# A change to a kernel

A Trainium2 kernel in raw Bass. Each change is traced through the code before it is run; then its result is given, and at the end why.

## The inputs

From the reference program:

~~~python
D_MODEL = 1024
BATCH = 1
SEQ = 256
DEPTH = 2
HEAD_DIM = 64
EPS = 1e-6
SWA_Q_HEADS = 8
SWA_KV_HEADS = 2
SWA_GROUP = SWA_Q_HEADS // SWA_KV_HEADS
WINDOW = 128
BLOCK = 128
SWA_WIDTH = SWA_Q_HEADS * HEAD_DIM
KV_WIDTH = SWA_KV_HEADS * HEAD_DIM
SSM_WIDTH = D_MODEL // 2
SSM_GROUP_CH = 16
SSM_GROUPS = SSM_WIDTH // SSM_GROUP_CH
SSM_STATE = 64
DT_MIN = 0.001
DT_MAX = 0.1
EVEN_IN = SWA_WIDTH + 2 * KV_WIDTH + SSM_WIDTH
EVEN_MIX = SWA_WIDTH + SSM_WIDTH
SB_HEADS = D_MODEL // HEAD_DIM
SB_WIDTH = SB_HEADS * HEAD_DIM
SB_BLOCK = 128
D_FF = -(-8 * D_MODEL // (3 * 256)) * 256
N_EVEN = (DEPTH + 1) // 2
N_ODD = DEPTH // 2
DEPTH_2 = 1
GLA_HEADS = 4
GLA_DK = 64
GLA_DV = 128
GLA_LOWRANK = 16
GLA_TAU = 16.0
GLA_CHUNK = 64
MOBA_HEADS = 8
MOBA_DH = 64
MOBA_BLOCK = 256
MOBA_TOPK = 3
MOBA_QCHUNK = 128
REL_BUCKETS = 32
REL_MAX_DIST = 128
MEM_LEN = 256
MEM_HEADS = 4
MEM_DH = 128
N_GROUPS = 4
EXPERTS_PER_GROUP = 8
N_EXPERTS = N_GROUPS * EXPERTS_PER_GROUP
def setup_inputs(seed=0):
    out = dict(first_inputs(seed))
    for name, value in second_inputs(seed + 1).items():
        if name != "x":
            out[name + "_2"] = value
    return out
def setup_inputs(seed=0):
    import zlib
    import numpy as np
    out = dict(_drawn_inputs(seed))
    spreads = {}
    factors = {'even_norm': 3.682,
     'q_norm': 5.761,
     'k_norm': 8.0,
     'sinks': 4.31,
     'ssm_a_re': 56.502,
     'ssm_c_im': 2.692,
     'ssm_b_glu': 8.0,
     'odd_norm': 2.729,
     'g_mem_2': 8.0,
     'g_mix_2': 3.109,
     'b_alpha_2': 3.601,
     'g_gla_head_2': 3.69,
     'g_cross_2': 8.0,
     'b_router_group_2': 28.896,
     'b_router_expert_2': 57.288,
     'g_final_2': 8.057,
     'g_moe_2': 8.0,
     'w_router_group_2': 2.77,
     'w_router_expert_2': 2.835}
    for name, (base, spread) in spreads.items():
        noise = np.random.default_rng([zlib.crc32(name.encode()), seed]).standard_normal(out[name].shape)
        drawn = base * np.exp(spread * noise) if base else spread * noise
        out[name] = __import__('jax').numpy.asarray(drawn.astype(out[name].dtype))
    for name, factor in factors.items():
        out[name] = (out[name] * factor).astype(out[name].dtype)
    return out
~~~

## The kernel

This version passes the check below. Parts that the changes do not touch are left out, as marked.

~~~python
from contextlib import ExitStack
import math
import numpy as np
import concourse.bass as bass
from concourse import mybir
F32 = mybir.dt.float32
F32R = mybir.dt.float32r
I32 = mybir.dt.int32
U32 = mybir.dt.uint32
ALU = mybir.AluOpType
ACT = mybir.ActivationFunctionType
AX = mybir.AxisListType
P = 128
T = 256
D = 1024
KT = D // P
# ... lines 17 to 19 left out
STATES, GROUP_CH = 64, 16
STATE_TILES = 16
CHUNK = 4
CHUNKS = T // CHUNK
# ... lines 24 to 31 left out
SLABS = 12
RING = 6
HI_SLABS = 4
PIECE = 2048
UNIT = 256
FFN_UNITS = D_FF // UNIT
# ... lines 38 to 51 left out
FIRST_PIECE = {}
# ... lines 53 to 61 left out
EXPERT_FREE = [None if slab == 7 else FIRST_PIECE["c_q"] + 2 if slab == 6 else FIRST_PIECE["mem_v"] + 2 if slab >= 8 else
               max(k for k in range(FIRST_PIECE["moe"]) if k % RING == slab) + 1 for slab in EXPERT_SLAB]
VA = ["v", "a"]
# ... lines 65 to 72 stand in the diff
                ("sb1_pt", VA * 4), ("sb1_o", VA)]
             + [("norm3", ["v"] * 4), ("norm4", ["v"] * 4),
                ("g_q", ["a"]), ("g_k", ["a"]), ("g_v", ["a"] * 2), ("g_r", ["a"] * 2), ("g_alr", ["v"]),
# ... lines 76 to 89 left out
ROW_NORM = {0: 0, 1: 8, 2: 16, 3: 24, 4: 32, 6: 40, 7: 48, 5: 56}
ROW_LOADS, MISC_LOADS = 17, 9
RESIDUAL_NO = {"even_out": 0, "ffn0": 1, "odd_out": 2, "ffn1": 3, "mix_out": 4, "c_out": 5, "moe": 6}
ROW_D, ROW_BGLU, ROW_BALPHA, ROW_QN, ROW_KN, ROW_ARE, ROW_AIM, ROWS = 64, 68, 72, 74, 75, 76, 92, 108
ROW_MOE, COLS = ROWS, ROWS + KT
# ... lines 95 to 106 left out
        self.engine, self.sem, self.count = engine, sem, 0
    def mark(self, instruction):
        self.count += 1
        instruction.then_inc(self.sem, 1)
        return self.count
    def done(self, instruction):
        self.engine.wait_ge(self.sem, self.mark(instruction))
def build(nc, a, out):
    with ExitStack() as ctx:
        def sb(name, shape, dt=F32):
            return ctx.enter_context(nc.sbuf_tensor(name, shape, dt))
# ... lines 118 to 121 left out
        def sem(name):
            return ctx.enter_context(nc.semaphore(name))
        ring_byte = next_byte()
        ring = sb("ring", [P, SLABS, PIECE])
        X = sb("X", [P, 2, D])
        XN = sb("XN", [P, 2, D])
        HT_byte = next_byte()
        HT = sb("HT", [P, KT, T])
        MT = sb("MT", [P, KT, T])
        ident = sb("ident", [P, P])
        cols = sb("cols", [P, COLS])
# ... lines 133 to 148 left out
        sm = sb("sm", [P, 160])
        ssm = sb("ssm", [P, 24, 16])
        ARENA = 16900
        arena_byte = next_byte()
        arena = sb("arena", [P, ARENA])
# ... lines 154 to 164 left out
        scr = at(8192, 16, T)
        uT = at(14848, 4, T)
        qkv = at(13312, 2, 768)
        W1T = at(0, 2, STATE_TILES, P)
        W2 = [arena[:, 4096 + 2560 * i:6656 + 2560 * i].rearrange("p (t d c) -> p t d c", d=CHUNK + 1, c=32) for i in range(2)]
        W3 = at(9216, STATE_TILES, P)
        Ec, Es = at(11264, STATE_TILES, CHUNKS), at(12288, STATE_TILES, CHUNKS)
        U4 = at(15872, STATE_TILES, CHUNKS)
        W1n = [ring[:, RING + i, :].rearrange("p (t j c) -> p t j c", j=CHUNK, c=32) for i in range(2)]
        braw = MT[:, 0:2, :]
        craw = MT[:, 2:4, :].rearrange("p a (b c) -> p a b c", c=STATES)
        Cc = [MT[:, 2 + i, :].rearrange("p (t c) -> p t c", c=GROUP_CH) for i in range(2)]
        zC = [MT[:, 4 + 2 * i:6 + 2 * i, :].rearrange("p a (b c) -> p (a b) c", c=P) for i in range(2)]
        decay = MT[:, 4:8, :].rearrange("p a (b c) -> p (a b) c", c=CHUNKS)
        parity = sm[:, 97:99]
        yT = XN[:, 0, :].rearrange("p (a b) -> p a b", a=4)
        G = [XN[:, i, :].rearrange("p (t c) -> p t c", c=CHUNKS) for i in range(2)]
        swa = ring[:, SLABS - 4:SLABS, :].rearrange("p a b -> p (a b)")
        S0, PT0 = (swa[:, 3072 * i:3072 * (i + 1)].rearrange("p (a b) -> p a b", a=8) for i in range(2))
        kdup = swa[:, 6144:6656].rearrange("p (a b c) -> p a b c", a=2, b=2)
        swa_qT = swa[:, 6656:7680].rearrange("p (a b) -> p a b", a=4)
        swa_kT = swa[:, 7680:8192].rearrange("p (a b) -> p a b", a=2)
# ... lines 187 to 192 stand in the diff
        oq, ok, ov = at(0, 8, T), at(2048, 8, T), at(4096, 2, D)
        S1, A1, R1 = at(6144, 8, 384), at(9216, 8, 384), at(12288, 8, 384)
        g_q, g_k, g_v, g_r = at(0, 2, T), at(512, 2, T), at(1024, 2, 512), at(2048, 2, 512)
# ... lines 196 to 227 left out
        ps = ctx.enter_context(nc.psum_tensor("ps", [P, 8, 512], F32))
        bias_dram = nc.dram_tensor("bias_rows", (8, P, 384), F32, kind="Internal").ap()
        loaded = [sem(f"slot{i}_loaded") for i in range(RING)]
# ... lines 231 to 233 left out
        x_loaded, mem_loaded = [sem("x_loaded_0"), sem("x_loaded_1")], sem("mem_loaded")
        rows_loaded, ssm_loaded, misc_loaded = sem("rows_loaded"), sem("ssm_loaded"), sem("misc_loaded")
# ... lines 236 to 240 left out
        ident_ready, consts_ready = sem("ident_ready"), sem("consts_ready")
        bank_full = sem("bank_full")
        emptied = {"v": sem("vector_emptied"), "a": sem("scalar_emptied")}
# ... lines 244 to 249 left out
        s_decay = sem("ssm_decay_ready")
        s_ops, s_pow, s_zc, s_cc = (sem("ssm_operands_zeroed"), sem("ssm_powers_ready"), sem("ssm_c_spread"),
                                    sem("ssm_c_turned"))
        s_w1 = {"v": sem("input_weights_re"), "g": sem("input_weights_im")}
        s_w2 = {"v": sem("output_weights_re"), "g": sem("output_weights_im")}
# ... lines 255 to 260 stand in the diff
        swa_qn = sem("swa_qk_normed")
        scored, expd, probs = sem("scores_ready"), sem("exp_ready"), sem("probs_ready")
# ... lines 263 to 282 left out
        v_order, a_order, g_order = sem("vector_order"), sem("scalar_order"), sem("gpsimd_order")
        def full_count(name, i):
            return TILE_NO[(name, i)] + 1
# ... lines 286 to 290 left out
        def open_tile(pe, name, i):
            n = TILE_NO[(name, i)]
            if n >= 4:
                pe.wait_ge(emptied[TILE_WHO[n - 4]], TILE_WHO[:n - 3].count(TILE_WHO[n - 4]))
            return bank(name, i)
        def full_tile(eng, name, i):
            eng.wait_ge(bank_full, full_count(name, i))
            return bank(name, i)
        def wait_emptied(eng, name, i):
            who, n = emptied_count(name, i)
            eng.wait_ge(emptied[who], n)
        def wait_all_emptied(eng, name):
            n = TILE_COUNT[name]
            for i in range(max(0, n - 2), n):
                wait_emptied(eng, name, i)
        def over_teams(eng, first, team, lower=None, peel=False):
# ... lines 307 to 326 left out
        def _(sp):
# ... lines 328 to 461 left out
            for tb in range(2):
                sp.wait_ge(fin, tb + 1)
                sp.dma_start(out[0, tb * P:(tb + 1) * P, :], XN[:, tb, :]).then_inc(out_stored, 16)
            sp.wait_ge(out_stored, 32)
        @block.gpsimd
        def _(pool):
            o = Order(pool, g_order)
            o.done(pool.memset(ident[:, :], 0.0))
            pool.affine_select(out=ident[:, :], in_=ident[:, :], compare_op=ALU.not_equal, fill=1.0, base=0,
                               pattern=[[-1, P]], channel_multiplier=1).then_inc(ident_ready, 1)
# ... lines 472 to 486 left out
            o.done(pool.affine_select(out=causal[:, :], in_=causal[:, :], compare_op=ALU.is_ge, fill=0, base=0,
                                      pattern=[[1, P]], channel_multiplier=-1))
            pool.memset(causal[0:GLA_CHUNK, GLA_CHUNK:P], 0)
            for c in (T - 1, 383):
# ... lines 491 to 505 stand in the diff
            pool.wait_ge(g_order, c)
            pool.nop().then_inc(s_ops, 1)
            pool.wait_ge(g_order, o.count)
            pool.nop().then_inc(s_ops, 1)
# ... lines 510 to 516 left out
            pool.wait_ge(g_order, o.count)
            for g in range(2):
                n, c = slice(64 * g, 64 * g + 64), slice(16 * g, 16 * g + 16)
# ... lines 520 to 525 stand in the diff
            pool.wait_ge(g_order, o.count)
            for g in range(2):
                n, c = slice(64 * g, 64 * g + 64), slice(16 * g, 16 * g + 16)
# ... lines 529 to 539 stand in the diff
            o.done(pool.memset(bias_row[:, 383:384], NEG))
            pool.dma_start(bias_dram, bias_row[:, :].unsqueeze(1).to_broadcast([8, P, 384])).then_inc(bias_stored, 16)
            hd = qkv[:, :, 0:640].rearrange("p b (h d) -> p b h d", d=64)
# ... lines 543 to 552 left out
            pool.nop().then_inc(swa_qn, 1)
            pool.dma_start(moe_gain, a["g_moe_2"][0].rearrange("(p k) -> p k", k=KT)).then_inc(moe_gain_loaded, 16)
            pool.wait_ge(bias_stored, 16)
            pool.wait_ge(bank_full, full_count("norm4", 3))
# ... lines 557 to 560 left out
            pool.wait_ge(bank_full, full_count("g_oT", 1))
# ... lines 562 to 567 left out
            pool.iota(slot_no, [[0, TEAM], [1, SLOTS]], base=0, channel_multiplier=0,
                      allow_small_or_imprecise_dtypes=True).then_inc(moe_consts, 1)
            pool.dma_start(gfin, a["g_final_2"].partition_broadcast(P)).then_inc(gfin_loaded, 16)
        @block.scalar
        def _(act):
# ... lines 573 to 579 left out
            def norm_sq(n, src):
                for tb in range(2):
# ... lines 582 to 587 left out
                    act.activation(XN[:, tb, :], src[:, tb, :], ACT.Square, scale=1.0 / 32,
                                   accum_out=ms[:, 2 * n + tb:2 * n + tb + 1]).then_inc(mean_sq, 1)
            def norm_columns(n, dst=HT):
                for i in (1, 3):
                    b = full_tile(act, f"norm{n}", i)
                    for kk in range(2):
                        kt = 2 * i + kk
                        ins = act.activation(dst[:, kt, :], b[:, kk * T:(kk + 1) * T], ACT.Copy,
                                             scale=cols[:, ROW_NORM[n] + kt:ROW_NORM[n] + kt + 1])
                    ins.then_inc(emptied["a"], 1)
            def empty(name, i, dst, rearr=None, scale=1.0, n=512):
                b = full_tile(act, name, i)[:, 0:n]
                if rearr:
                    b = b.rearrange("p (a b) -> p a b", a=rearr)
                act.activation(dst, b, ACT.Copy, scale=scale).then_inc(emptied["a"], 1)
            def softmax_exp(name, S, heads, spans, scale=1.0):
                act.wait_ge(scored, ATT[name] + 1)
                for k, (c0, c1) in enumerate(spans):
                    for h in range(heads):
                        i = k * heads + h
                        ins = act.activation(S[:, h, c0:c1], S[:, h, c0:c1], ACT.Exp, bias=sm[:, 16 + i:17 + i],
                                             scale=scale, accum_out=sm[:, 32 + i:33 + i])
# ... lines 610 to 613 left out
            def norm_columns_split(n, hi=HT_hi):
                for i in (1, 3):
                    b = full_tile(act, f"norm{n}", i)
                    for kk in range(2):
                        kt = 2 * i + kk
                        ins = act.activation(hi[:, kt, :], b[:, kk * T:(kk + 1) * T], ACT.Copy,
                                             scale=cols[:, ROW_NORM[n] + kt:ROW_NORM[n] + kt + 1])
                    ins.then_inc(ht_hi, 1)
            def piece_hi_part(name, n, it=None):
# ... lines 623 to 625 left out
                act.wait_ge(loaded[k % RING], turn if it is None else it * (16 * LOOP_PIECES // RING) + turn)
# ... lines 627 to 629 left out
                act.activation(piece_hi[:, h % HI_SLABS, :], ring[:, k % RING, :], ACT.Copy).then_inc(hi_made, 1)
            def glu(layer):
                base = layer * FFN_UNITS
                def unit(u, pieces, it=None):
                    act.wait_ge(gu_full, base + u + 1 if it is None else it * 4 + (base + u + 1))
                    act.activation(GE[:, u % 2, :], ps[:, 2 * (u % 2), :], ACT.Exp, scale=-1.0).then_inc(gate_exp, 1)
# ... lines 636 to 645 left out
            act.activation(dt_rows.rearrange("j (g n) -> j g n", g=2), log_dt.unsqueeze(2).to_broadcast([16, 2, STATES]),
                           ACT.Exp).then_inc(s_dt, 1)
            act.wait_ge(s_th, 1)
            act.activation(ssm[:, 9, :], ssm[:, 3, :], ACT.Exp, scale=float(CHUNK))
            act.activation(ssm[:, 4, :], ssm[:, 3, :], ACT.Exp).then_inc(s_decay, 1)
# ... lines 651 to 672 stand in the diff
                for j in range(CHUNK):
                    o.mark(act.activation(W3.rearrange("p (i r) c -> p r i c", r=4)[32 * j:32 * j + 32, r, :, 32 * j:P],
                                          b[32 * r:32 * r + 32, :, 0:P - 32 * j], ACT.Copy))
# ... lines 676 to 701 stand in the diff
            act.wait_ge(s_bneg, 1)
            for i in range(2):
                b = full_tile(act, "glu", i)
                for f in range(2):
                    ins = act.activation(scr[:, 8 + 2 * i + f, :], b[:, f * T:(f + 1) * T], ACT.Exp, scale=-1.0,
                                         bias=ssm[:, 20, 2 * i + f:2 * i + f + 1])
                ins.then_inc(emptied["a"], 1)
# ... lines 709 to 729 left out
            for half in range(2):
# ... lines 731 to 734 left out
                act.activation(A1, A1, ACT.Ln, bias=one[:, 0:1]).then_inc(expd, 1)
# ... lines 736 to 855 left out
        def _(pe):
# ... lines 857 to 892 left out
            def token_major(name, count, src=HT, first=0):
                for i in range(first, first + count):
                    w = piece(FIRST_PIECE[name] + i, 8)
                    b = open_tile(pe, name, i)
                    for tb in range(2):
                        for kt in range(KT):
                            ins = pe.matmul(b[:, tb * 256:(tb + 1) * 256], src[:, kt, tb * P:(tb + 1) * P], w[:, kt, :],
                                            start=(kt == 0), stop=(kt == KT - 1))
                            if i > first and tb == kt == 0:
                                ins.then_inc(piece_used, 1)
                    ins.then_inc(bank_full, 1)
                pe.wait_ge(bank_full, full_count(name, first + count - 1))
                pe.nop().then_inc(piece_used, 1)
# ... lines 906 to 965 left out
            def glu(layer, peel=3):
# ... lines 967 to 1003 left out
                pe.nop().then_inc(piece_used, 1)
            def scores(name, q, k, heads=range(8)):
                for h in heads:
                    b = open_tile(pe, name + "_s", h)
                    pe.matmul(b[:, 0:T], q(h)[:, P:T], k(h)[:, 0:T], start=True, stop=True)
                    pe.matmul(b[:, T:384], q(h)[:, 0:P], k(h)[:, 0:P], start=True, stop=True).then_inc(bank_full, 1)
            def turn_probs(name, S, ready, heads=range(8)):
                pe.wait_ge(ready[0], ready[1])
                for h in heads:
# ... lines 1013 to 1015 left out
                    ins.then_inc(bank_full, 1)
            def weighted_values(name, PT, v):
                for t in range(2):
# ... lines 1019 to 1026 left out
                    ins.then_inc(bank_full, 1)
                wait_all_emptied(pe, name + "_o")
            pe.wait_ge(ident_ready, 1)
            pe.wait_ge(rows_loaded, 16 * ROW_LOADS)
            pe.transpose(open_tile(pe, "cols", 0)[:, 0:ROWS], rows[:, :], ident[0:ROWS, 0:ROWS])
            pe.wait_ge(s_dt, 1)
            pe.transpose(bank("cols", 0)[:, P:P + 16], dt_rows, ident[0:16, 0:16]).then_inc(bank_full, 1)
            norm(0)
            feature_major("u", 2)
            pe.wait_ge(s_zc, 1)
            for i in range(2):
                b = open_tile(pe, "ssm_c", i)
# ... lines 1039 to 1062 stand in the diff
            for t in range(STATE_TILES):
                r, i = t % 4, t // 4
                for part in range(2):
                    ins = pe.matmul(b[32 * r:32 * r + 32, i * P:(i + 1) * P], W1n[part][:, t, CHUNK - 1, :],
# ... lines 1067 to 1072 stand in the diff
                for t in range(8 * half, 8 * half + 8):
                    o = ps[:, 4 + half, CHUNKS * (t % 8):CHUNKS * (t % 8 + 1)]
                    pe.matmul(o, W3[:, t, :], U4[:, t, :], start=True, stop=False, skip_group_check=True)
# ... lines 1076 to 1078 left out
                ins.then_inc(s_y, 1)
            pe.wait_ge(swa_qn, 1)
            for i in range(2):
                b = open_tile(pe, "swa_qT", i)
# ... lines 1083 to 1086 left out
                ins.then_inc(bank_full, 1)
            b = open_tile(pe, "swa_kT", 0)
            for kv in range(2):
                for tb in range(2):
                    ins = pe.transpose(b[:, kv * T + tb * P:kv * T + (tb + 1) * P], kdup[:, tb, kv, :], ident[:, :])
            ins.then_inc(bank_full, 1)
            wait_all_emptied(pe, "swa_qT")
# ... lines 1094 to 1100 stand in the diff
            output_part("even_out_a", range(2), 0, 4)
            for i in range(2):
                pe.wait_ge(s_mixin, i + 1)
# ... lines 1104 to 1376 left out
        def _(ve):
# ... lines 1378 to 1400 left out
            def empty(name, i, dst, rearr=None, scale=None, n=512):
                b = full_tile(ve, name, i)[:, 0:n]
                if rearr:
                    b = b.rearrange("p (a b) -> p a b", a=rearr)
                if scale is None:
                    ve.tensor_copy(dst, b).then_inc(emptied["v"], 1)
                else:
                    ve.tensor_scalar(dst, b, scale, None, ALU.mult).then_inc(emptied["v"], 1)
# ... lines 1409 to 1449 left out
            def norm_columns_split(n, hi=HT_hi, lo=HT_lo):
                for i in range(4):
# ... lines 1452 to 1464 left out
                    ins.then_inc(emptied["v"], 1)
            def piece_lo_part(name, n, it=None):
# ... lines 1467 to 1469 left out
                ve.tensor_tensor(piece_lo[k % RING][:, :], ring[:, k % RING, :],
                                 piece_hi[:, h % HI_SLABS, :].bitcast(F32), ALU.subtract).then_inc(split, 1)
            def glu(layer):
                base = layer * FFN_UNITS
                def unit(u, pieces, it=None):
# ... lines 1475 to 1490 left out
                    ve.tensor_tensor(HB_lo[:, buf, :], H, HB_hi[:, buf, :].bitcast(F32), ALU.subtract).then_inc(hidden, 1)
# ... lines 1492 to 1494 left out
                with ve.Fori(0, (FFN_UNITS - 3) // LOOP_UNITS) as it:
                    for u in range(1, 1 + LOOP_UNITS):
# ... lines 1497 to 1502 stand in the diff
            ve.tensor_copy(cols[:, 0:ROWS], b[:, 0:ROWS]).then_inc(emptied["v"], 1)
            ve.wait_ge(emptied["v"], 1)
            are, aim = cols[:, ROW_ARE:ROW_ARE + 16], cols[:, ROW_AIM:ROW_AIM + 16]
            K = lambda i: ssm[:, i, :]
            o.mark(ve.tensor_scalar(cols[:, ROW_QN:ROW_QN + 1], cols[:, ROW_QN:ROW_QN + 1], 0.125, None, ALU.mult))
            ve.tensor_scalar(ssm[:, 20, 0:4], cols[:, ROW_BGLU:ROW_BGLU + 4], -1.0, None, ALU.mult).then_inc(s_bneg, 1)
            o.mark(ve.tensor_tensor(K(3), are, K(1), ALU.mult))
            o.done(ve.tensor_tensor(K(2), aim, K(1), ALU.mult))
            magic = 1.5 * 2.0 ** 23
# ... lines 1512 to 1515 left out
            o.done(ve.tensor_scalar(K(9), K(9), magic, None, ALU.subtract))
            for c in (c1, c2, c3):
                o.done(ve.scalar_tensor_tensor(K(2), K(9), -c, K(2), ALU.mult, ALU.add))
            o.done(ve.tensor_scalar(K(5), K(2), 3.1415925, -3.1415925, ALU.min, ALU.max))
# ... lines 1520 to 1525 stand in the diff
            o.mark(ve.tensor_tensor(K(10), mag, cos, ALU.mult))
            o.done(ve.tensor_tensor(K(11), mag, sin, ALU.mult))
            lam = [[p[:, :, d] for p in pow_l] for d in range(CHUNK)]
            for p, k in zip(pow_l, (10, 11)):
                o.mark(ve.tensor_copy(p[:, :, 0], K(k)))
            ve.wait_ge(v_order, o.count)
            def product(out, x, y):
# ... lines 1533 to 1535 left out
                ve.wait_ge(v_order, o.count)
# ... lines 1537 to 1556 left out
            ve.wait_ge(v_order, o.count)
            small = lambda v: v[:, :, 0:CHUNK - 1]
            of_w = lambda k: K(k).unsqueeze(2).to_broadcast([P, STATE_TILES, CHUNK - 1])
            back = [p[:, :, CHUNK - 2::-1] for p in pow_w]
            for out_, sign, (x, y) in ((0, ALU.subtract, (14, 15)), (1, ALU.add, (15, 14))):
                o.mark(ve.tensor_tensor(small(pow_t[0]), small(pow_l[0]), of_w(x), ALU.mult))
# ... lines 1563 to 1574 stand in the diff
            ve.wait_ge(b_loaded, 32)
            ve.wait_ge(s_ops, 1)
            ve.wait_ge(bank_full, full_count("norm0", 3))
# ... lines 1578 to 1580 left out
            ve.wait_ge(v_order, o.count)
            for g in range(2):
                n, c = slice(64 * g, 64 * g + 64), slice(16 * g, 16 * g + 16)
# ... lines 1584 to 1589 stand in the diff
                    n, c = slice(64 * g, 64 * g + 64), slice(16 * g, 16 * g + 16)
                    ve.tensor_scalar(Cc[i][n], b[n, :, c], sign, None, ALU.mult)
                ve.tensor_scalar(W2[i][:, :, 0, :], b, sign, None, ALU.mult).then_inc(emptied["v"], 1)
            wait_emptied(ve, "ssm_c", 1)
            ve.nop().then_inc(s_cc, 1)
            for i in range(2):
                o.mark(ve.tensor_tensor(vtmp[i], per_j(Cc[i]), per_c(pow_l[i]), ALU.mult))
            ve.wait_ge(v_order, o.count)
            for g in range(2):
                n, c = slice(64 * g, 64 * g + 64), slice(16 * g, 16 * g + 16)
# ... lines 1600 to 1632 stand in the diff
                ec, es = hs(Ec), hs(Es)
                vre, vim = ps[:, 4 + half, :], ps[:, 6 + half, :]
                ve.wait_ge(s_v, half + 1)
                for d, x, y in ((p0, vre, ec), (p1, vim, es), (p2, vim, ec), (p3, vre, es)):
                    o.mark(ve.tensor_tensor(d, x, y, ALU.mult))
                ve.wait_ge(v_order, o.count)
                o.mark(ve.tensor_tensor(p0, p0, p1, ALU.add))
                o.done(ve.tensor_tensor(p2, p2, p3, ALU.subtract))
                for g_, d in zip(G, (p0, p2)):
                    o.mark(ve.tensor_tensor_scan(hs(g_), hs(decay), d, 0.0, ALU.mult, ALU.add))
                ve.wait_ge(v_order, o.count)
# ... lines 1644 to 1685 stand in the diff
            for i in range(2):
                e = scr[:, 8 + 2 * i:10 + 2 * i, :]
# ... lines 1688 to 1690 left out
                ve.tensor_tensor(MT[:, 4 + 2 * i:6 + 2 * i, :], e, y[:, 2 * i:2 * i + 2, :], ALU.mult).then_inc(s_mixin, 1)
# ... lines 1692 to 1710 left out
            flat = lambda v: v.rearrange("p a b -> p (a b)")
            for half in range(2):
                name = f"sb{half}"
                masked_scores(name, S1, lambda h: [(0, 384, mask_sb[:, :])])
                ve.nop().then_inc(scored, 1)
# ... lines 1716 to 2030 left out
~~~

## The check

Each version is built for the chip and then run in the instruction-level simulator with its race detector on. The run must end, and the outputs must be finite and agree with the reference within bounds. A version can fail by a data race, a semaphore race, a deadlock, NaN or inf, wrong values, a read of memory that it has not written, or a refusal by the build. The simulator fills memory that was never written with NaN and refuses most reads of bytes that still belong to an earlier tile.

## Change 1, to the kernel above

~~~diff
--- before.py
+++ after.py
@@ -65,8 +65,8 @@
 ATTENTION = [("_s", ["v"] * 8), ("_pt", VA * 4), ("_o", ["v", "a"])]
 def attention_tiles(name):
     return [(name + part, who) for part, who in ATTENTION]
-TILE_PLAN = ([("cols", ["v"]), ("norm0", VA * 2), ("u", ["a"] * 2), ("ssm_c", ["v"] * 2), ("kv", ["a"]),
-              ("ssm_w", ["a"] * 8), ("q", ["a"] * 2), ("ssm_k", ["a"]), ("swa_qT", VA), ("swa_kT", ["v"]),
+TILE_PLAN = ([("cols", ["v"]), ("norm0", VA * 2), ("u", ["a"] * 2), ("ssm_c", ["v"] * 2), ("ssm_w", ["a"] * 8),
+              ("kv", ["a"]), ("q", ["a"]), ("ssm_k", ["a"]), ("q", ["a"]), ("swa_qT", ["a"] * 2), ("swa_kT", ["v"]),
               ("swa_s", ["v"] * 8)]
              + [("glu", ["a"] * 2), ("swa_pt", VA * 4), ("swa_o", VA), ("norm1", ["v"] * 4), ("norm2", ["v"] * 4), ("odd_q0", VA), ("odd_k0", VA), ("sb0_s", ["v"] * 8), ("odd_v0", VA),
                 ("odd_q1", VA), ("odd_k1", VA), ("sb0_pt", VA * 4), ("sb0_o", VA), ("sb1_s", ["v"] * 8), ("odd_v1", VA),
@@ -187,6 +187,8 @@
         turned = [swa[:, 1024 * i:1024 * (i + 1)].rearrange("p (t c) -> p t c", c=CHUNKS) for i in range(4)]
         Xs = [swa[:, 4096 + 1024 * i:5120 + 1024 * i].rearrange("p (t c) -> p t c", c=CHUNKS) for i in range(2)]
         wtmp = [swa[:, 4096 + 1024 * i:5120 + 1024 * i].rearrange("p (t j c) -> p t j c", j=CHUNK, c=GROUP_CH) for i in range(2)]
+        chunk_no = swa[:, 8064:8128]
+        half_pi = sm[:, 99:100]
         pow_w = [swa[:, 7680 + 64 * i:7744 + 64 * i].rearrange("p (t j) -> p t j", j=CHUNK) for i in range(2)]
         pow_l = [swa[:, 7808 + 64 * i:7872 + 64 * i].rearrange("p (t j) -> p t j", j=CHUNK) for i in range(2)]
         pow_t = [swa[:, 7936 + 64 * i:8000 + 64 * i].rearrange("p (t j) -> p t j", j=CHUNK) for i in range(2)]
@@ -255,6 +257,8 @@
         s_w3, s_u4, s_dec = sem("chunk_weights_ready"), sem("chunked_inputs_ready"), sem("chunk_decay_ready")
         s_v, s_x, s_y = sem("chunk_inputs_full"), sem("chunk_states_ready"), sem("chunk_outputs_full")
         s_yc = sem("outputs_moved_by_scalar")
+        s_par, s_u4v = sem("group_parity_ready"), sem("chunked_inputs_by_vector")
+        s_ph, s_tab = sem("chunk_phases_ready"), sem("rotation_table_ready")
         swa_sq, swa_r = sem("swa_squares_ready"), sem("swa_roots_ready")
         s_gel, s_gele, s_yT = sem("gelu_arg_ready"), sem("gelu_exp_ready"), sem("gelu_ready")
         s_bneg, s_mixin = sem("glu_bias_ready"), sem("ssm_out_ready")
@@ -491,15 +495,19 @@
                 pool.memset(scan_heads[:, c:c + 1], 0.0)
             for c in range(0, T, GLA_CHUNK):
                 pool.memset(scan_chunks[:, c:c + 1], 0.0)
+            pool.iota(chunk_no, [[1, CHUNKS]], base=0, channel_multiplier=0, allow_small_or_imprecise_dtypes=True)
             pool.iota(iota8[:, :], [[1, 8]], base=0, channel_multiplier=0,
                       allow_small_or_imprecise_dtypes=True).then_inc(consts_ready, 1)
+            o.mark(pool.memset(ring[:, RING, :], 0.0))
+            o.mark(pool.memset(ring[:, RING + 1, :], 0.0))
+            for tb in range(2):
+                pool.wait_ge(x_loaded[tb], 16)
+            pool.wait_ge(rows_loaded, 16 * ROW_LOADS)
             for i, name in enumerate(("ssm_b_re", "ssm_b_im")):
                 pool.dma_start(braw[:, i, :].rearrange("p (j c) -> p j c", c=GROUP_CH),
                                a[name][0].rearrange("(j g) n c -> (g n) j c", g=2)).then_inc(b_loaded, 16)
             for i, name in enumerate(("ssm_c_re", "ssm_c_im")):
                 pool.dma_start(craw[:, i], a[name][0].rearrange("(i g) c n -> (g c) i n", g=8)).then_inc(ssm_loaded, 16)
-            o.mark(pool.memset(ring[:, RING, :], 0.0))
-            o.mark(pool.memset(ring[:, RING + 1, :], 0.0))
             for w in W2:
                 c = o.mark(pool.memset(w[:, :, 1:, :], 0.0))
             o.mark(pool.memset(W3, 0.0))
@@ -520,6 +528,11 @@
                 o.mark(pool.tensor_tensor(W1n[1][n, :, :, c], wtmp[0][n], wtmp[1][n], ALU.add))
             pool.wait_ge(g_order, o.count)
             pool.nop().then_inc(s_w1["g"], 1)
+            pool.wait_ge(s_decay, 1)
+            pool.wait_ge(bank_full, full_count("ssm_c", 1))
+            o.done(pool.tensor_copy(decay, ssm[:, 9, :].unsqueeze(2).to_broadcast([P, STATE_TILES, CHUNKS])))
+            o.done(pool.memset(decay[:, :, 0:1], 0.0))
+            pool.nop().then_inc(s_dec, 1)
             pool.wait_ge(s_cc, 1)
             for t, x, y in zip(wtmp, (1, 0), (0, 1)):
                 o.mark(pool.tensor_tensor(t, per_j(Cc[x]), per_c(pow_l[y]), ALU.mult))
@@ -529,11 +542,6 @@
                 o.mark(pool.tensor_tensor(W2[1][n, :, 1:, c], wtmp[0][n], wtmp[1][n], ALU.subtract))
             pool.wait_ge(g_order, o.count)
             pool.nop().then_inc(s_w2["g"], 1)
-            pool.wait_ge(s_decay, 1)
-            pool.wait_ge(bank_full, full_count("ssm_c", 1))
-            o.done(pool.tensor_copy(decay, ssm[:, 9, :].unsqueeze(2).to_broadcast([P, STATE_TILES, CHUNKS])))
-            o.done(pool.memset(decay[:, :, 0:1], 0.0))
-            pool.nop().then_inc(s_dec, 1)
             pool.wait_ge(misc_loaded, 16 * MISC_LOADS)
             for b, lo, hi in bucket_ranges():
                 pool.tensor_copy(bias_row[:, T - 1 - hi:T - lo], relT[:, b:b + 1].to_broadcast([8, hi - lo + 1]))
@@ -651,22 +659,49 @@
             act.activation(ssm[:, 7, :], ssm[:, 5, :], ACT.Sin)
             act.activation(ssm[:, 8, :], ssm[:, 6, :], ACT.Sin).then_inc(s_trig, 1)
             norm_columns(0)
-            for i in range(2):
-                empty("u", i, uT[:, 2 * i:2 * i + 2, :], 2)
-            wait_emptied(act, "u", 1)
             by_chunk = lambda v, r, j: v.rearrange("p i (c j) -> p j i c", j=CHUNK)[32 * r:32 * r + 32, j]
             by_tile = lambda v, r, j: v.rearrange("p (i r) c -> p r i c", r=4)[32 * j:32 * j + 32, r]
-            for r in range(4):
-                for j in range(CHUNK):
-                    o.mark(act.activation(by_tile(U4, r, j), by_chunk(uT, r, j), ACT.Copy))
+            def chunked_inputs(half, js):
+                for r in range(4):
+                    for j in js:
+                        o.mark(act.activation(by_tile(U4[:, 8 * half:8 * half + 8, :], r, j),
+                                              by_chunk(uT[:, 2 * half:2 * half + 2, :], r, j), ACT.Copy))
+            def input_weights(tiles):
+                for i in tiles:
+                    part, g = i // 2 % 2, 2 * (i // 4) + i % 2
+                    b = full_tile(act, "ssm_w", i).rearrange("p (a b) -> p a b", a=4)
+                    act.activation(W1T[:, part, 4 * g:4 * g + 4, :], b, ACT.Copy).then_inc(emptied["a"], 1)
+            act.wait_ge(s_ph, 1)
+            act.activation(Es, Es, ACT.Sin, scale=-2 * 3.1415925)
+            act.activation(Ec, Ec, ACT.Sin, scale=-2 * 3.1415925, bias=half_pi).then_inc(s_tab, 1)
+            empty("u", 0, uT[:, 0:2, :], 2)
+            act.wait_ge(ssm_loaded, 32)
+            act.wait_ge(s_par, 1)
+            for i in range(2):
+                for g in range(2):
+                    ins = act.activation(zC[i][:, :, 64 * g:64 * g + 64], craw[:, i], ACT.Copy, scale=parity[:, g:g + 1])
+            ins.then_inc(s_zc, 1)
+            wait_emptied(act, "u", 0)
+            chunked_inputs(0, range(CHUNK))
             act.wait_ge(a_order, o.count)
             act.nop().then_inc(s_u4, 1)
+            empty("u", 1, uT[:, 2:4, :], 2)
+            input_weights(range(4))
+            wait_emptied(act, "u", 1)
+            chunked_inputs(1, range(2))
+            act.wait_ge(a_order, o.count)
+            act.nop().then_inc(s_u4, 1)
+            input_weights(range(4, 8))
             empty("kv", 0, qkv[:, :, 512:768], 2)
-            for i in range(8):
-                b = full_tile(act, "ssm_w", i).rearrange("p (a b) -> p a b", a=4)
-                act.activation(W1T[:, i // 4, 4 * (i % 4):4 * (i % 4) + 4, :], b, ACT.Copy).then_inc(emptied["a"], 1)
-            for i in range(2):
-                empty("q", i, qkv[:, :, 256 * i:256 * i + 256], 2)
+            empty("q", 0, qkv[:, :, 0:256], 2)
+            wait_emptied(act, "q", 0)
+            squares = HT[:, :, :].rearrange("p a b -> p (a b)")
+            def head_squares(heads):
+                for tb in range(2):
+                    for h in heads:
+                        o.mark(act.activation(squares[:, 640 * tb + 64 * h:640 * tb + 64 * h + 64],
+                                              qkv[:, tb, 64 * h:64 * h + 64], ACT.Square, scale=0.125,
+                                              accum_out=sm[:, 100 + 10 * tb + h:101 + 10 * tb + h]))
             b = full_tile(act, "ssm_k", 0).rearrange("p (i c) -> p i c", i=4)
             act.wait_ge(s_ops, 2)
             for r in range(4):
@@ -676,26 +711,25 @@
             act.wait_ge(a_order, o.count)
             act.nop().then_inc(s_w3, 1)
             act.nop().then_inc(emptied["a"], 1)
+            empty("q", 1, qkv[:, :, 256:512], 2)
             wait_emptied(act, "q", 1)
-            act.wait_ge(bank_full, full_count("q", 1))
-            squares = HT[:, :, :].rearrange("p a b -> p (a b)")
-            for tb in range(2):
-                for h in range(10):
-                    o.mark(act.activation(squares[:, 640 * tb + 64 * h:640 * tb + 64 * h + 64], qkv[:, tb, 64 * h:64 * h + 64], ACT.Square, scale=0.125,
-                                          accum_out=sm[:, 100 + 10 * tb + h:101 + 10 * tb + h]))
+            head_squares(range(10))
             act.wait_ge(a_order, o.count)
             act.nop().then_inc(swa_sq, 1)
             for half in range(2):
                 act.wait_ge(s_y, half + 1)
                 b = ps[:, 4 + half, :].rearrange("p (t c) -> p t c", c=CHUNKS)
-                for j in range(2 * half, CHUNK):
+                for j in range(2):
                     for r in range(4):
                         o.mark(act.activation(by_chunk(yT[:, 2 * half:2 * half + 2, :], r, j), by_tile(b, r, j), ACT.Copy))
-            act.wait_ge(a_order, o.count)
-            act.nop().then_inc(s_yc, 1)
-            act.wait_ge(s_gel, 1)
-            act.activation(scr[:, 4:8, :], scr[:, 0:4, :], ACT.Exp, scale=-1.0).then_inc(s_gele, 1)
-            empty("swa_qT", 1, swa_qT[:, 2:4, :], 2, scale=cols[:, ROW_QN:ROW_QN + 1])
+                act.wait_ge(a_order, o.count)
+                act.nop().then_inc(s_yc, 1)
+            for i in range(2):
+                empty("swa_qT", i, swa_qT[:, 2 * i:2 * i + 2, :], 2, scale=cols[:, ROW_QN:ROW_QN + 1])
+            for half in range(2):
+                act.wait_ge(s_gel, half + 1)
+                act.activation(scr[:, 4 + 2 * half:6 + 2 * half, :], scr[:, 2 * half:2 * half + 2, :], ACT.Exp,
+                               scale=-1.0).then_inc(s_gele, 1)
             act.wait_ge(scored, 1)
             act.activation(sm[:, 48:64], sm[:, 64:80], ACT.Exp)
             softmax_exp("swa", S0, 8, ((0, T), (T, 384))).then_inc(expd, 1)
@@ -1039,24 +1073,29 @@
                 for jq in range(4):
                     ins = pe.transpose(b[:, jq * P:(jq + 1) * P], zC[i][:, jq, :], ident[:, :])
                 ins.then_inc(bank_full, 1)
-            token_major("kv", 1)
             for i in range(8):
-                pe.wait_ge(s_w1["v" if i < 4 else "g"], 1)
+                part, g = i // 2 % 2, 2 * (i // 4) + i % 2
+                pe.wait_ge(s_w1["g" if part else "v"], 1)
                 b = open_tile(pe, "ssm_w", i)
                 for r in range(4):
                     ins = pe.transpose(b[:, r * P:(r + 1) * P],
-                                       W1n[i // 4][:, 4 * (i % 4) + r, :, :].rearrange("p j c -> p (j c)"), ident[:, :])
+                                       W1n[part][:, 4 * g + r, :, :].rearrange("p j c -> p (j c)"), ident[:, :])
                 ins.then_inc(bank_full, 1)
-            token_major("q", 1)
-            pe.wait_ge(s_u4, 1)
-            wait_all_emptied(pe, "ssm_w")
-            for half in range(2):
+            def chunk_inputs(half):
                 for t in range(8 * half, 8 * half + 8):
                     c = slice(CHUNKS * (t % 8), CHUNKS * (t % 8 + 1))
                     for i in range(2):
                         ins = pe.matmul(ps[:, 4 + 2 * i + half, c], W1T[:, i, t, :], U4[:, t, :], start=True, stop=True)
                 ins.then_inc(s_v, 1)
-            token_major("q", 1, first=1)
+            pe.wait_ge(s_u4, 1)
+            wait_emptied(pe, "ssm_w", 3)
+            chunk_inputs(0)
+            token_major("kv", 1)
+            wait_all_emptied(pe, "ssm_w")
+            pe.wait_ge(s_u4, 2)
+            pe.wait_ge(s_u4v, 1)
+            chunk_inputs(1)
+            token_major("q", 1)
             pe.wait_ge(s_w2["v"], 1)
             pe.wait_ge(s_w2["g"], 1)
             b = open_tile(pe, "ssm_k", 0)
@@ -1067,6 +1106,7 @@
                                     W2[part][:, t, 0:CHUNK, :].rearrange("p d c -> p (d c)"), start=(part == 0),
                                     stop=(part == 1), skip_group_check=True)
             ins.then_inc(bank_full, 1)
+            token_major("q", 1, first=1)
             pe.wait_ge(s_w3, 1)
             for half in range(2):
                 pe.wait_ge(s_x, half + 1)
@@ -1094,7 +1134,7 @@
             wait_emptied(pe, "swa_kT", 0)
             scores("swa", lambda h: swa_qT[64 * (h % 2):64 * (h % 2) + 64, h // 2, :],
                    lambda h: swa_kT[64 * (h % 2):64 * (h % 2) + 64, h // 4, :])
-            pe.wait_ge(s_yT, 1)
+            pe.wait_ge(s_yT, 2)
             feature_major("glu", 1, uT, 4)
             turn_probs("swa", S0, (probs, 1))
             weighted_values("swa", PT0, lambda h, kb: qkv[:, kb, 640 + 64 * (h // 4):704 + 64 * (h // 4)])
@@ -1497,6 +1537,9 @@
                         unit(u, (3 * u + 4, 3 * u + 5, 3 * u + 6), it)
                 unit(FFN_UNITS - 2, (3 * FFN_UNITS - 2, 3 * FFN_UNITS - 1))
                 unit(FFN_UNITS - 1, ())
+            ve.wait_ge(ident_ready, 1)
+            ve.memset(half_pi, math.pi / 2)
+            ve.tensor_reduce(parity, ident.rearrange("p (a b c) -> p b a c", a=4, b=2), AX.XY, ALU.add).then_inc(s_par, 1)
             norm(0, X)
             b = full_tile(ve, "cols", 0)
             ve.tensor_copy(ssm[:, 1, :], b[:, P:P + 16])
@@ -1520,6 +1563,14 @@
             o.done(ve.scalar_tensor_tensor(K(6), K(5), -1.0, K(5), ALU.mult, ALU.max))
             ve.tensor_scalar(K(6), K(6), -1.0, math.pi / 2, ALU.mult, ALU.add).then_inc(s_th, 1)
             norm_columns(0)
+            ve.wait_ge(consts_ready, 1)
+            o.done(ve.tensor_scalar(K(22), K(2), CHUNK / (2 * math.pi), None, ALU.mult))
+            o.done(ve.tensor_tensor(Es, K(22).unsqueeze(2).to_broadcast([P, STATE_TILES, CHUNKS]),
+                                    chunk_no.unsqueeze(1).to_broadcast([P, STATE_TILES, CHUNKS]), ALU.mult))
+            whole = lambda v: v.rearrange("p t c -> p (t c)")
+            o.done(ve.tensor_scalar(whole(Ec), whole(Es), 1.0, magic, ALU.mult, ALU.add))
+            o.done(ve.scalar_tensor_tensor(whole(Es), whole(Ec), magic, whole(Es), ALU.subtract, ALU.subtract))
+            ve.scalar_tensor_tensor(whole(Ec), whole(Es), -1.0, whole(Es), ALU.mult, ALU.max).then_inc(s_ph, 1)
             ve.wait_ge(s_trig, 1)
             ve.wait_ge(s_decay, 1)
             mag, sin, cos = K(4), K(7), K(8)
@@ -1563,12 +1614,6 @@
                 o.done(ve.tensor_tensor(small(pow_t[1]), small(pow_l[1]), of_w(y), ALU.mult))
                 o.done(ve.tensor_tensor(back[out_], small(pow_t[0]), small(pow_t[1]), sign))
             ve.nop().then_inc(s_pow, 1)
-            o.done(ve.tensor_reduce(parity, ident.rearrange("p (a b c) -> p b a c", a=4, b=2), AX.XY, ALU.add))
-            ve.wait_ge(ssm_loaded, 32)
-            for i in range(2):
-                for g in range(2):
-                    ins = ve.tensor_scalar(zC[i][:, :, 64 * g:64 * g + 64], craw[:, i], parity[:, g:g + 1], None, ALU.mult)
-            ins.then_inc(s_zc, 1)
             per_c = lambda v: v.unsqueeze(3).to_broadcast([P, STATE_TILES, CHUNK, GROUP_CH])
             per_j = lambda v: v.unsqueeze(2).to_broadcast([P, STATE_TILES, CHUNK, GROUP_CH])
             vtmp = [XN[:, i, :].rearrange("p (t j c) -> p t j c", j=CHUNK, c=GROUP_CH) for i in range(2)]
@@ -1584,6 +1629,14 @@
                 o.mark(ve.tensor_tensor(W1n[0][n, :, :, c], vtmp[0][n], vtmp[1][n], ALU.subtract))
             ve.wait_ge(v_order, o.count)
             ve.nop().then_inc(s_w1["v"], 1)
+            by_chunk = lambda v, r, j: v.rearrange("p i (c j) -> p j i c", j=CHUNK)[32 * r:32 * r + 32, j]
+            by_tile = lambda v, r, j: v.rearrange("p (i r) c -> p r i c", r=4)[32 * j:32 * j + 32, r]
+            wait_emptied(ve, "u", 1)
+            for r in range(4):
+                for j in range(2, CHUNK):
+                    o.mark(ve.tensor_copy(by_tile(U4[:, 8:16, :], r, j), by_chunk(uT[:, 2:4, :], r, j)))
+            ve.wait_ge(v_order, o.count)
+            ve.nop().then_inc(s_u4v, 1)
             for i, sign in enumerate((1.0, -1.0)):
                 b = full_tile(ve, "ssm_c", i).rearrange("p (t c) -> p t c", c=32)
                 for g in range(2):
@@ -1600,33 +1653,8 @@
                 o.mark(ve.tensor_tensor(W2[0][n, :, 1:, c], vtmp[0][n], vtmp[1][n], ALU.add))
             ve.wait_ge(v_order, o.count)
             ve.nop().then_inc(s_w2["v"], 1)
-            def double_angle(x):
-                o.mark(ve.tensor_tensor(K(21), x[0], x[0], ALU.mult))
-                o.mark(ve.tensor_tensor(K(22), x[1], x[1], ALU.mult))
-                o.done(ve.tensor_tensor(K(23), x[0], x[1], ALU.mult))
-                o.mark(ve.tensor_tensor(K(18), K(21), K(22), ALU.subtract))
-                o.done(ve.tensor_scalar(K(19), K(23), 2.0, None, ALU.mult))
-            o.mark(ve.memset(Ec[:, :, 0:1], 1.0))
-            o.mark(ve.memset(Es[:, :, 0:1], 0.0))
-            double_angle((cos, sin))
-            double_angle((K(18), K(19)))
-            n = 1
-            while n < CHUNKS:
-                t0 = XN[:, 0, 0:16 * n].rearrange("p (j t) -> p j t", t=n)
-                t1 = XN[:, 1, 0:16 * n].rearrange("p (j t) -> p j t", t=n)
-                pc = K(18).unsqueeze(2).to_broadcast([P, 16, n])
-                psn = K(19).unsqueeze(2).to_broadcast([P, 16, n])
-                o.mark(ve.tensor_tensor(t0, Ec[:, :, 0:n], pc, ALU.mult))
-                o.done(ve.tensor_tensor(t1, Es[:, :, 0:n], psn, ALU.mult))
-                o.done(ve.tensor_tensor(Ec[:, :, n:2 * n], t0, t1, ALU.subtract))
-                o.mark(ve.tensor_tensor(t0, Ec[:, :, 0:n], psn, ALU.mult))
-                o.done(ve.tensor_tensor(t1, Es[:, :, 0:n], pc, ALU.mult))
-                o.done(ve.tensor_tensor(Es[:, :, n:2 * n], t0, t1, ALU.add))
-                n *= 2
-                if n < CHUNKS:
-                    double_angle((K(18), K(19)))
             ve.wait_ge(s_dec, 1)
-            ve.wait_ge(s_w2["g"], 1)
+            ve.wait_ge(s_tab, 1)
             for half in range(2):
                 hs = lambda v: v[:, 8 * half:8 * half + 8, :].rearrange("p t c -> p (t c)")
                 p0, p1, p2, p3 = (hs(v) for v in turned)
@@ -1644,42 +1672,44 @@
                 for d, x, y in ((p0, G[0], ec), (p1, G[1], es), (p2, G[0], es), (p3, G[1], ec)):
                     o.mark(ve.tensor_tensor(d, hs(x), y, ALU.mult))
                 ve.wait_ge(v_order, o.count)
+                ve.wait_ge(s_w2["g"], 1)
                 o.mark(ve.tensor_tensor(hs(Xs[0]), p0, p1, ALU.subtract))
                 o.done(ve.tensor_tensor(hs(Xs[1]), p2, p3, ALU.add))
                 ve.nop().then_inc(s_x, 1)
             ve.wait_ge(swa_sq, 1)
             rsqrt(sm[:, 100:120], sm[:, 140:160])
             ve.nop().then_inc(swa_r, 1)
-            by_chunk = lambda v, r, j: v.rearrange("p i (c j) -> p j i c", j=CHUNK)[32 * r:32 * r + 32, j]
-            by_tile = lambda v, r, j: v.rearrange("p (i r) c -> p r i c", r=4)[32 * j:32 * j + 32, r]
-            ve.wait_ge(s_y, 2)
-            b = ps[:, 5, :].rearrange("p (t c) -> p t c", c=CHUNKS)
-            for j in range(2):
-                for r in range(4):
-                    o.mark(ve.tensor_copy(by_chunk(yT[:, 2:4, :], r, j), by_tile(b, r, j)))
-            ve.wait_ge(v_order, o.count)
-            ve.wait_ge(s_yc, 1)
-            for i in range(4):
-                o.mark(ve.scalar_tensor_tensor(uT[:, i, :], uT[:, i, :], cols[:, ROW_D + i:ROW_D + i + 1],
-                                               yT[:, i, :], ALU.mult, ALU.add))
-            ve.wait_ge(v_order, o.count)
             y, t, e = uT, scr[:, 0:4, :], scr[:, 4:8, :]
-            o.done(ve.tensor_tensor(t, y, y, ALU.mult))
-            o.done(ve.tensor_scalar(t, t, 0.044715, 1.0, ALU.mult, ALU.add))
-            o.done(ve.scalar_tensor_tensor(t.rearrange("p a b -> p (a b)"), t.rearrange("p a b -> p (a b)"),
-                                           2 * math.sqrt(2 / math.pi), y.rearrange("p a b -> p (a b)"),
-                                           ALU.mult, ALU.mult))
-            ve.tensor_scalar(t, t, -87.0, None, ALU.max).then_inc(s_gel, 1)
-            empty("swa_qT", 0, swa_qT[:, 0:2, :], 2, scale=cols[:, ROW_QN:ROW_QN + 1])
+            for half in range(2):
+                hs = lambda v: v[:, 2 * half:2 * half + 2, :]
+                flat = lambda v: v.rearrange("p a b -> p (a b)")
+                ve.wait_ge(s_y, half + 1)
+                b = ps[:, 4 + half, :].rearrange("p (t c) -> p t c", c=CHUNKS)
+                for j in range(2, CHUNK):
+                    for r in range(4):
+                        o.mark(ve.tensor_copy(by_chunk(hs(yT), r, j), by_tile(b, r, j)))
+                ve.wait_ge(v_order, o.count)
+                ve.wait_ge(s_yc, half + 1)
+                for i in range(2 * half, 2 * half + 2):
+                    o.mark(ve.scalar_tensor_tensor(uT[:, i, :], uT[:, i, :], cols[:, ROW_D + i:ROW_D + i + 1],
+                                                   yT[:, i, :], ALU.mult, ALU.add))
+                ve.wait_ge(v_order, o.count)
+                o.done(ve.tensor_tensor(hs(t), hs(y), hs(y), ALU.mult))
+                o.done(ve.tensor_scalar(hs(t), hs(t), 0.044715, 1.0, ALU.mult, ALU.add))
+                o.done(ve.scalar_tensor_tensor(flat(hs(t)), flat(hs(t)), 2 * math.sqrt(2 / math.pi), flat(hs(y)),
+                                               ALU.mult, ALU.mult))
+                ve.tensor_scalar(hs(t), hs(t), -87.0, None, ALU.max).then_inc(s_gel, 1)
             empty("swa_kT", 0, swa_kT, 2, scale=cols[:, ROW_KN:ROW_KN + 1])
             spans = ((0, T), (T, 384))
             masked_scores("swa", S0, lambda h: [(0, 384, mask_swa[:, :])])
             ve.wait_ge(misc_loaded, 16 * MISC_LOADS)
             maxima(S0, 8, spans, sink=sinks[:, :])
-            ve.wait_ge(s_gele, 1)
-            o.done(ve.tensor_scalar(e, e, 1.0, None, ALU.add))
-            o.done(ve.reciprocal(e, e))
-            ve.tensor_tensor(y, y, e, ALU.mult).then_inc(s_yT, 1)
+            for half in range(2):
+                hs = lambda v: v[:, 2 * half:2 * half + 2, :]
+                ve.wait_ge(s_gele, half + 1)
+                o.done(ve.tensor_scalar(hs(e), hs(e), 1.0, None, ALU.add))
+                o.done(ve.reciprocal(hs(e), hs(e)))
+                ve.tensor_tensor(hs(y), hs(y), hs(e), ALU.mult).then_inc(s_yT, 1)
             normalise(S0, 8, spans, 1, sink=True)
             pt_even("swa", PT0, 384)
             empty("swa_o", 0, MT[:, 0:2, :], 2)
~~~

### Trace

1. Hunks in order.
 - TILE_PLAN: `ssm_w` goes before `kv`, `q` is split around `ssm_k`, and both `swa_qT` tiles go to "a".
 - Views: `chunk_no` (swa 8064:8128) and `half_pi` (sm column 99).
 - Semaphores: `s_par`, `s_u4v`, `s_ph`, `s_tab`.
 - Pool: new iota, ring memsets moved up, waits before the b/c DMAs, and `decay` built earlier.
 - ACT: Sin tables into Es/Ec, `zC`, U4 in halves, `W1T` in a new order, `q` 1 after `ssm_k`, yT j 0 and 1 of both halves, both `swa_qT`, Exp by halves.
 - PE: new `ssm_w` order, `chunk_inputs(half)`, `q` 1 moved, `s_yT` to 2.
 - DVE: parity at the start, phases in Es/Ec, j 2 and 3 of U4's second half, double-angle removed, gelu by halves in scr.

2. Tile numbers: cols 0, norm0 1-4, u 5-6, ssm_c 7-8, ssm_w 9-16, kv 17, q0 18, ssm_k 19, q1 20, swa_qT 21-22, swa_kT 23. PE issues them in that order. ACT empties u0, u1, ssm_w 0-3, ssm_w 4-7, kv, q0, ssm_k, q1, swa_qT 0-1, which is the order of the "a" entries. The code that fills TILE_NO for a name listed twice is left out, so nothing is concluded from it.

3. Can the opening part deadlock? PE waits `s_zc`, given by ACT after `s_ph`, u0, `ssm_loaded` and `s_par`. DVE gives `s_par` first, and `s_ph` after `norm_columns(0)`, which PE has already fed. Tile 11 (ssm_w 2) needs tile 7, emptied by DVE after `s_u4v`. That needs u1, which ACT empties after `chunked_inputs(0, ...)` with no further wait on PE beyond u1. Tile 13 needs ssm_w 0, emptied by ACT next. No cycle appears.

4. `W1T` mapping: i=0,1 give part 0, g 0 and 1; i=2,3 give part 1, g 0 and 1; i=4 gives part 0, g 2; i=7 gives part 1, g 3. After ssm_w 3, tiles 0-7 of both parts are present, matching `wait_emptied(pe, "ssm_w", 3)` before `chunk_inputs(0)`. The second half waits for all of ssm_w, `s_u4` at 2 and `s_u4v`. U4 half 1 receives j 0,1 from ACT and j 2,3 from DVE, at disjoint partitions `32 * j`. This is complete.

5. Is the table right? K(22) is theta*4/(2pi). Es becomes the phase in turns, Ec is the phase plus magic, then Es = round(x) - x, then Ec = |Es|. Sin(-2*3.1415925*Es) is sin of the phase. Sin(pi/2 - 2*3.1415925*|f|) is its cosine. Arguments stay within 3.1415925. For chunk 0 this gives 0 and 1, as the removed memsets did; chunk 1 gives 4*theta, as two doublings did. At chunk 63 the phase is at most 126 turns, with rounding near 4e-6 turn, which is small.

6. Who writes `chunk_no`? Pool's iota, before the `iota8` that increments `consts_ready`; DVE waits for `consts_ready` before reading. `pow_t` ends at 8064, so the bytes do not meet. `half_pi` is memset by DVE before the instruction carrying `s_ph`, for which ACT waits. DVE waits `s_tab` before reading Ec and Es. These close.

7. `decay` shares MT 4-7 with `zC`. Pool still waits `full_count("ssm_c", 1)`, after which PE has read `zC`. `Xs` shares swa 4096:6144 with Pool's `wtmp`. The moved `ve.wait_ge(s_w2["g"], 1)` stands just before the first Xs write, while `turned` occupies 0:4096 only. Both close.

8. `squares` overwrites HT. The removed wait on q1's bank_full is covered by `wait_emptied(act, "q", 1)`, since q1 is emptied only after it is full, and q1 is PE's last printed HT reader here. This closes.

9. PSUM during the output stage. Bank 4 is read by ACT at j 0,1 (partitions 0-63) and DVE at j 2,3 (64-127). The Trainium skill's PSUM page states that collisions are per bank and 32-partition quadrant, so these readers are apart. PE's half 1 writes bank 5. PE rewrites bank 4 only after `s_x` 1, when DVE has finished reading `vre`.

10. yT and G share XN[:, 0]. ACT writes yT half 0 (columns 0:512) after `s_y` 1, while DVE may still work on G half 1, which is columns 512:1024. These are disjoint. G half 0 was consumed before `s_x` 1.

11. The scratch of the gelu is the next question: what lies under `scr` once `s_y` is only 1? `scr = at(8192, 16, T)`, so `hs(t)` for half 0 is scr[:, 0:2], arena 8192:8704. W2[1] is arena 6656:9216, 160 floats per tile (5 x 32). Tiles 8 to 15 therefore occupy 7936:9216, and the write covers part of tile 9, tiles 10 and 11, and most of tile 12.

12. Who still reads W2[1]? ssm_k reads d 0 to 3 and is finished. In the output loop PE opens each accumulation with `W3[:, t, :]`, `stop=False`; the three lines that finish it are left out. The matmuls there must consume Xs, for which the loop waits (`s_x`, half + 1), and the output weights `W2[..., 1:, :]`, whose slot d = 4 no printed reader uses. So half 1 reads W2[1] tiles 8 to 15, bytes under the scratch.

13. Is that read ordered before the DVE write? DVE's waits in trip half = 0 are `s_y` at 1 and `s_yc` at 1. `s_y` reaches 1 at the last matmul of half 0. ACT's first `s_yc` follows its own `s_y` wait at 1. Neither depends on half 1. `swa_sq` depends on q1, issued by PE before this loop. `s_x` runs from DVE to PE and orders nothing backwards. So `o.done(ve.tensor_tensor(hs(t), hs(y), hs(y), ALU.mult))` in trip 0 and PE's half-1 reads at 8192:8704 have no order between them.

14. The removed code had `ve.wait_ge(s_y, 2)` before any scr write, and that wait covered the overlap. The new loop reaches `s_y` 2 only in its second trip, after the first scr writes. PE may well be ahead in time, but the skill's overview says unsynchronised concurrent access to one memory is a real hazard, and no semaphore separates the two.

15. Other halves of the scratch. ACT's Exp of half 0 writes scr[4:6], 9216:9728, which is W3 tiles 0 to 3; PE used them before `s_y` 1, and the chain through `s_gel` reaches ACT. Half 1 writes 8704:9216 and 9728:10240 after `s_y` 2. Only the first trip is exposed. The later `s_gele` and `s_yT` counts reach 2 and match their waits.

16. Weighing: no deadlock, wrong table or uninitialised read was found. The finding is the unordered pair in SBUF: DVE's half-0 gelu scratch against PE's half-1 reads of W2[1]. It rests on the left-out matmuls using W2[1], which the buffer's remaining slot and purpose make nearly certain. The forecast is a data race reported by the detector; values would probably be right otherwise.

Verdict before the run: it fails with a data race (chance of passing: 12 in 100).

### Result

The version failed with a data race.

~~~text
RaceCondition: Single-core race (core 0)
WRITE(arena) without proper synchronization with prior op READ(arena) which is PE instruction #232, but this WRITE is only synchronized with PE instructions through #226.
Prior Instruction I-2467 :  PE Matmult out=[dt.float32@ps_set+2625:[[4096, 128], [1, 63]]] in=[dt.float32@ring_set+22080:[[24576, 128], [1, 63]], dt.float32@arena_set+8128:[[16900, 128], [1, 128]]] start_tensor_calc=False stop_tensor_calc=True tile_size=(128, 128) tile_position=(0, 0) 
Current Instruction I-8747 : DVE TensorTensor wait:S[vector_order]>=133 out=[dt.float32@arena_set+8192:[[16900, 128], [1, 512]]] in=[dt.float32@arena_set+14848:[[16900, 128], [1, 512]], dt.float32@arena_set+14848:[[16900, 128], [1, 512]]] op=AluOpType.mult  update:S[vector_order]++1
~~~

## Trying a fix

Steps 11 to 14 found it. DVE's I-8747 is trip 0's `hs(t)` square, writing arena 8192:8704; PE's I-2467 (#232) reads 8128:8256, tile 9 slot 1 of `W2[1]`, into bank 5. DVE was synchronised only through #226; the half-1 `s_y` is missing.

~~~diff
--- before.py
+++ after.py
@@ -1695,4 +1695,5 @@
                                                    yT[:, i, :], ALU.mult, ALU.add))
                 ve.wait_ge(v_order, o.count)
+                ve.wait_ge(s_y, 2)
                 o.done(ve.tensor_tensor(hs(t), hs(y), hs(y), ALU.mult))
                 o.done(ve.tensor_scalar(hs(t), hs(t), 0.044715, 1.0, ALU.mult, ALU.add))
~~~

`s_y` reaches 2 on the last half-1 output matmul, after every read of `W2[1]`, so both scratch writes and the Exp behind `s_gel` follow it. PE needs only `s_x` 2 and `s_w3` for that half, both given without this loop, so no cycle arises. The half-0 output moves and the `uT` update stay ahead of the wait. The remaining risk is a later fault in the rearranged attention part that this race hid. Chance of passing: 86 in 100.

The patched version passed the check.

The pass confirms that the wait closes the reported race and that the check finds no later one; the patched version was not run on a chip. One detail above is wrong: the 128 columns 8128:8256 that I-2467 reads are slots 1 to 4 of tile 9, not slot 1 alone, and the write from 8192 on meets slots 3 and 4. It cures the fault. It gives up the overlap of the half-0 gelu arithmetic and its Exp with PE's half-1 output matmuls. Moving `t` off `W2[1]` instead, for instance into `W1T`'s range, whose printed readers are done, would likely keep that overlap; left-out views may share it.

## Why change 1 failed

The deciding rule, that a semaphore must order engines sharing memory, comes from the overview page of the Trainium skill. Before the change, `ve.wait_ge(s_y, 2)` stood ahead of every gelu scratch write, so both output halves had finished with the weights. The new loop kept only the half's own count, and its `s_yc` wait at 1 follows half 0 as well.

On a chip PE could read squares as weights if it lags; how often is not run.

The trace in hindsight. Steps 11 to 14 decided it, and they hold.

Step 12 rested on three left-out matmul lines. The result settles that: the read of `W2[1]` has `stop_tensor_calc=True`, and its other operand, at ring 22080, is `Xs[1]` tile 9. Step 2 left the repeated `q` name open; the patched version keeps that plan, so the build and check accept it.

To carry over. When a stage is split into halves and its wait drops from the final count to the half's count, list which buffers the other half still reads, and compare their byte ranges with every scratch write of the first half.
